# A change to a kernel

A Trainium2 kernel in raw Bass. Each change is traced through the code before it is run; then its result is given, and at the end why.

## The inputs

From the reference program:

~~~python
D_MODEL = 1024
BATCH = 1
SEQ = 512
DEPTH = 2
DEC_BATCH = 8
DEC_SEQ = 4
PAST_LEN = 2048
PAGE_SIZE = 128
MIX_WIDTH = D_MODEL
HEAD_DIM = 64
GLA_HEADS = 4
GLA_DV = (MIX_WIDTH // 2) // GLA_HEADS
GLA_DK = GLA_DV // 2
GLA_QK_W = GLA_HEADS * GLA_DK
GLA_V_W = GLA_HEADS * GLA_DV
GATE_RANK = 16
GATE_NORM = 16.0
GLA_CHUNK = 64
SWA_HEADS = (MIX_WIDTH - GLA_V_W) // HEAD_DIM
SWA_KV_HEADS = 2
SWA_GROUP = SWA_HEADS // SWA_KV_HEADS
SWA_Q_W = SWA_HEADS * HEAD_DIM
SWA_KV_W = SWA_KV_HEADS * HEAD_DIM
WINDOW = 128
ROT_DIM = HEAD_DIM // 4
ROPE_THETA = 500000.0
D_FF = 2816
EPS = 1e-6
IN_SPLITS = (GLA_QK_W, GLA_QK_W, GLA_V_W, GLA_V_W, GATE_RANK, SWA_Q_W, SWA_KV_W, SWA_KV_W)
IN_WIDTH = 2 * GLA_QK_W + 2 * GLA_V_W + GATE_RANK + SWA_Q_W + 2 * SWA_KV_W
kernel_name = 'hymba_gla_swa_macaron_step'
_drawn_inputs = setup_inputs
def setup_inputs(seed: int = 0) -> dict:
    key = jax.random.key(seed)
    ks = jax.random.split(key, 24)
    f32 = jnp.float32
    win_buf = min(WINDOW, PAST_LEN)
    def nrm(k, shape, scale):
        return jax.random.normal(k, shape, f32) * scale
    def gain(k, shape):
        return 1.0 + 0.02 * jax.random.normal(k, shape, f32)
    return {
        'x_prompt': nrm(ks[0], (BATCH, SEQ, D_MODEL), 1.0),
        'x_sample': nrm(ks[1], (DEC_BATCH, DEC_SEQ, D_MODEL), 1.0),
        'state_gla': nrm(ks[2], (DEPTH, DEC_BATCH, GLA_HEADS, GLA_DK, GLA_DV), 0.5),
        'cache_swa_k': nrm(ks[3], (DEPTH, DEC_BATCH, win_buf, SWA_KV_HEADS, HEAD_DIM), 1.0),
        'cache_swa_v': nrm(ks[4], (DEPTH, DEC_BATCH, win_buf, SWA_KV_HEADS, HEAD_DIM), 1.0),
        'norm_ffn1': gain(ks[5], (DEPTH, D_MODEL)),
        'w_ffn1_gu': nrm(ks[6], (DEPTH, D_MODEL, 2 * D_FF), D_MODEL ** -0.5),
        'w_ffn1_down': nrm(ks[7], (DEPTH, D_FF, D_MODEL), D_FF ** -0.5),
        'norm_mix': gain(ks[8], (DEPTH, D_MODEL)),
        'w_in': nrm(ks[9], (DEPTH, D_MODEL, IN_WIDTH), D_MODEL ** -0.5),
        'w_gate_up': nrm(ks[10], (DEPTH, GATE_RANK, GLA_QK_W), GATE_RANK ** -0.5),
        'b_gate': nrm(ks[11], (DEPTH, GLA_QK_W), 0.1),
        'gla_norm': gain(ks[12], (DEPTH, GLA_V_W)),
        'attn_sinks': nrm(ks[13], (DEPTH, SWA_HEADS), 0.5),
        'swa_norm': gain(ks[14], (DEPTH, SWA_Q_W)),
        'w_out': nrm(ks[15], (DEPTH, MIX_WIDTH, D_MODEL), MIX_WIDTH ** -0.5),
        'norm_ffn2': gain(ks[16], (DEPTH, D_MODEL)),
        'w_ffn2_gu': nrm(ks[17], (DEPTH, D_MODEL, 2 * D_FF), D_MODEL ** -0.5),
        'w_ffn2_down': nrm(ks[18], (DEPTH, D_FF, D_MODEL), D_FF ** -0.5),
        'norm_final': gain(ks[19], (D_MODEL,)),
    }
def setup_inputs(seed=0):
    import zlib
    import numpy as np
    out = dict(_drawn_inputs(seed))
    spreads = {}
    factors = {'norm_ffn1': 3.562,
     'gla_norm': 20.95,
     'attn_sinks': 4.601,
     'swa_norm': 12.931,
     'norm_ffn2': 6.334,
     'norm_final': 7.98}
    for name, (base, spread) in spreads.items():
        noise = np.random.default_rng([zlib.crc32(name.encode()), seed]).standard_normal(out[name].shape)
        drawn = base * np.exp(spread * noise) if base else spread * noise
        out[name] = __import__('jax').numpy.asarray(drawn.astype(out[name].dtype))
    for name, factor in factors.items():
        out[name] = (out[name] * factor).astype(out[name].dtype)
    return out
~~~

## The kernel

This version passes the check below. Parts that the changes do not touch are left out, as marked.

~~~python
from contextlib import ExitStack
import numpy as np
import concourse.bass as bass
from concourse import mybir
F32 = mybir.dt.float32
F32R = mybir.dt.float32r
I32 = mybir.dt.int32
ALU = mybir.AluOpType
ACT = mybir.ActivationFunctionType
AX_X = mybir.AxisListType.X
P = 128
D = 1024
DEPTH = 2
SEQ = 512
NB = 8
NT = 4
SAMP = NB * NT
T = SEQ + SAMP
TH = T // 2
KT = D // P
D_FF = 2816
FT = D_FF // P
WIN = 128
HD = 64
PAST = 2048
EPS = 1e-6
CHUNK = 64
NCHK = SEQ // CHUNK
NBLK = SEQ // WIN
GH = 4
DN_CH = -(-FT // KT)
CH_GU = 2 * FT
CH_FFN = CH_GU + KT * DN_CH
RING = 4
RAW = 2
IN_TILES = ["kS", "vS", "qS0", "qS1", "qS2", "qS3", "a", "kG0", "kG1", "qG0", "qG1",
            "vG0", "vG1", "vG2", "vG3", "rG0", "rG1", "rG2", "rG3"]
CH_IN = len(IN_TILES) + 1
CH_MIX = CH_IN + KT
CH_LAYER = 2 * CH_FFN + CH_MIX
CH_ALL = DEPTH * CH_LAYER + RING
assert CH_LAYER % RING == 0 and CH_IN % RING == 0
JOBS = ["kS", "vS", "qS0", "qS1", "qS2", "qS3", "a", "kG0", "z0", "kG1", "z1", "qG0", "qG1",
        "vG0", "vG1", "vG2", "vG3", "rG0", "rG1", "rG2", "squares", "rG3"] + [f"out{n}" for n in range(KT)]
UNITS = [(b, jj) for jj in range(2) for b in range(NBLK)]
def in_chunk(name):
    c = 0
    for n in IN_TILES:
        if n == name:
            return c
        c += 2 if n == "a" else 1
    raise KeyError(name)
def job_pair(i):
    return 2 if i == 2 else i % 2
def mixer_steps():
    n = len(UNITS)
    slot = {1: [("rope", 0)],
            2: [("vstr", 0), ("rope", 1), ("scan", 0)],
            3: [("rope", 2)],
            4: [("rope", 3)],
            6: [("rope", 4)],
            7: [("samp_q", 0)],
            10: [("gatef", 0), ("gatef", 1)],
            11: [("gate", 0)],
            12: [("decay", 0)],
            13: [("vtr", 0), ("keys", 0), ("gate", 1)],
            14: [("vtr", 1), ("decay", 1), ("samp_s", 0), ("nrm", n)],
            15: [("vtr", 2), ("keys", 1), ("samp_t", 0), ("kltr", 0), ("load_s0", 0)],
            16: [("samp_o", 0), ("store_kv", 0), ("kltr", 1), ("kltr", 2), ("vtr", 3),
                 ("vtr", 4), ("gs_att", 0)],
            17: [("gs_o", 0), ("att", 0), ("kv", 0), ("kv", 1)] + [("ssq", j) for j in range(4)],
            18: [("att", 1), ("o", 0), ("kv", 2), ("kv", 3), ("gs_kv", 0), ("gs_kv", 1), ("s_add", 0)],
            19: [("att", 2), ("o", 1), ("kv", 4), ("kv", 5), ("gs_kv", 2), ("gs_kv", 3)],
            20: [("s_norm", 0), ("smix", 0), ("smix", 1)],
            21: [("att", 3), ("smix", 2), ("o", 2), ("kv", 6), ("kv", 7), ("smix", 3)] +
                [("silu", j) for j in range(4)] + [("gs_kv", 4)],
            22: [("o", 3)] + [("gsq", h) for h in range(GH)] + [("gs_kv", 5), ("gs_kv", 6)],
            23: [("gss", 0), ("gs_kv", 7), ("store", 0)],
            24: [("gbc", 0), ("gbc", 1), ("gmix", 0)],
            25: [("gmix", 1), ("gbc", 2)],
            26: [("gbc", 3), ("gmix", 2)],
            27: [("gmix", 3)]}
    unit_slots = [4, 5, 6, 7, 9, 11, 12, 13, 14, 15]
    steps = [("load", 0)]
    for i, name in enumerate(JOBS):
        steps.append(("in", i))
        if i == 0:
            steps.append(("norm", 0))
        if name != "squares":
            steps.append(("evac", i))
        mine = slot.get(i, [])
        if i in unit_slots:
            u = unit_slots.index(i)
            steps += [("pv", u - 2)] * (0 <= u - 2 < n)
            steps += [x for x in mine if x[0] == "vtr"]
            steps += [("score", u)] * (0 <= u < n)
            steps += [("ptr", u - 1)] * (0 <= u - 1 < n)
            steps += [x for x in mine if x[0] in ("rope", "samp_q", "gate", "decay", "keys")]
            steps += [("nrm", u)] * (0 <= u < n)
            mine = [x for x in mine if x not in steps]
        steps += mine
    return steps
def trunk(nc, xT, stream, gains, lparams, wa2, cos_t, sin_t, swa_mask, samp_mask, gla_mask,
          glas_mask, bmask, ident_d, s0_d, kc_d, vc_d, y_d, s_p_d, kv_p_d, s_s_d, k_s_d, v_s_d):
    U = T * 4
    base = -(-nc.sbuf_base // 64) * 64
    plan = {"at": base}
    def sb(name, shape, dt=F32, at=None):
        size = int(np.prod(shape[1:])) * 4
        if at is None:
            at = plan["at"]
            plan["at"] += -(-size // 64) * 64
        return nc.alloc_sbuf_tensor_at(name, list(shape), dt, offset=at)
    ctx = ExitStack()
    with ctx:
        x = sb("x", [P, KT, T])
        h_hi = sb("h_hi", [P, KT, T], F32R)
# ... lines 118 to 124 left out
        rs = sb("rs", [P, T])
# ... lines 126 to 132 left out
        lp = sb("lp", [P, 44])
# ... lines 134 to 137 left out
        g_first = sb("g_first", [P, KT])
# ... lines 139 to 141 left out
        LG, BG, GG, SG, SK, SKS = 0, 24, 26, 30, 34, 42
        def mx(name, shape, off, dt=F32):
            assert off + int(np.prod(shape[1:])) * 4 <= 2 * FT * U, name
            return sb(name, shape, dt, at=arena + off)
# ... lines 146 to 193 left out
        ps = ctx.enter_context(nc.psum_tensor("ps", [P, 8, 512], F32))
        def pair(i):
            return ps[:, 2 * i:2 * i + 2, 0:TH]
        def halves(ap):
            return ap.rearrange("p (h n) -> p h n", h=2)
        def s_tile(u):
            return (g_buf, sq_buf)[u % 2][:, :, :].rearrange("p a n -> p (a n)")[:, 0:1024]
        def unit_rows(u):
            if u == len(UNITS):
                return [(g, slice(g * 512, g * 512 + WIN + SAMP)) for g in range(2)]
            return [(a, slice(a * 256 + (0 if UNITS[u][0] else WIN), (a + 1) * 256)) for a in range(4)]
        p_t = a_buf[:, :, :].rearrange("p a n -> p (a n)")
        def sq_tile(j):
            return (g_buf, sq_buf)[j // 2][:, j % 2, :]
        def go_out():
            return ps[:, 6, 0:4 * SAMP].rearrange("p (h b g t) -> p h b g t", h=2, b=NB, g=2)
        def mixed(k):
            hi, lo = (mixS_hi, mixS_lo) if k < 4 else (mixG_hi, mixG_lo)
            return hi[:, k % 4, :], lo[:, k % 4, :]
        def sem(name):
            return ctx.enter_context(nc.semaphore(name))
        raw_loaded = [sem(f"raw_loaded{i}") for i in range(RAW)]
        hi_ready = sem("hi_ready")
        lo_ready = sem("lo_ready")
        chunk_done = sem("chunk_done")
        gate_scaled = sem("gate_scaled")
        silu_done = sem("silu_done")
        up_used = sem("up_used")
        act_ready = sem("act_ready")
        down_used = sem("down_used")
        x_ready = sem("x_ready")
        sq_ready = sem("sq_ready")
        h_ready = sem("h_ready")
        h_step = sem("h_step")
        ssum_ready = sem("ssum_ready")
        norm_summed = sem("norm_summed")
        norm_root = sem("norm_root")
        rs_ready = sem("rs_ready")
        lp_loaded = sem("lp_loaded")
        x_loaded = [sem(f"x_loaded{n}") for n in range(KT)]
        start_loaded = sem("start_loaded")
        ones_set = sem("ones_set")
        eps_set = sem("eps_set")
        y_ready = sem("y_ready")
        y_stored = sem("y_stored")
        caches_moved = sem("caches_moved")
        mixer_left = sem("mixer_left")
        m_names = ["loaded", "s0_loaded", "stored", "kv_stored", "in_done", "in_used", "v_step", "a_step",
                   "roped", "vst_done", "vst_out", "score_done", "masked", "statted", "exped",
                   "normed", "ptr_done", "pt_out", "pv_done", "attn_out", "z_logged", "z_summed",
                   "z_exped", "kl_diff", "kl_exped", "kl_made", "kltr_done", "kl_out", "vtr_done",
                   "v_out", "ss_done", "q_set", "st_done", "st_out", "so_done", "so_out",
                   "att_done", "att_out", "kv_done", "state_made", "o_done", "o_out", "ga_done",
                   "ga_out", "go_done", "go_out", "klm_made", "gkv_done", "gkv_used", "r_silu",
                   "gsq", "gss_done", "g_root", "g_recip", "gbc_done", "ssq", "s_added", "ssum_done", "s_root", "q_paired",
                   "mix_made", "mix_high", "mix_ready", "kb_made"]
        m = {n: sem("m_" + n) for n in m_names}
        first, last = m[m_names[0]].num, m[m_names[-1]].num
        m_range = range(min(first, last), max(first, last) + 1)
        assert len(m_range) == len(m_names)
        STEPS = mixer_steps()
        def earlier(pos, step):
            return sum(x[0] == step for x in STEPS[:pos])
        B_STEPS = 2 * KT - 2
        N_LOADS = 9
        block = ctx.enter_context(nc.Block())
        @block.sync
        def _(sp):
            with sp.Fori(0, CH_ALL // RING) as i:
                for q in range(RING):
                    sp.wait_ge(lo_ready, i * RING + (q + 1 - RAW + RING))
                    sp.dma_start(w_raw[:, q % RAW, :], stream[i * RING + q]).then_inc(raw_loaded[q % RAW], 16)
            for n in range(KT):
                sp.wait_ge(y_ready, n + 1)
                sp.dma_start(y_d[:, n, :], x[:, n, :]).then_inc(y_stored, 16)
            sp.wait_ge(y_stored, KT * 16)
            sp.wait_ge(caches_moved, DEPTH * 32)
        @block.gpsimd
        def _(pool):
            pool.memset(ones[:, :], 1.0).then_inc(ones_set, 1)
            pool.sem_inc(lo_ready, RING)
            with pool.Fori(0, CH_ALL // RING) as i:
                for q in range(RING):
                    pool.wait_ge(hi_ready, i * RING + (q + 1))
                    pool.tensor_tensor(w_lo[:, q, :], w_raw[:, q % RAW, :], w_hi[:, q, :].bitcast(F32),
                                       ALU.subtract).then_inc(lo_ready, 1)
        @block.tensor
        def _(pe):
            pe.sem_inc(chunk_done, RING)
            def product(dst, slot, col, rhs_hi, rhs_lo, first, last):
                cols = slice(col, col + P)
                for w, r in ((w_hi, rhs_hi), (w_lo, rhs_hi), (w_hi, rhs_lo)):
                    for hf in range(2):
                        ins = pe.matmul(dst[:, hf, :], w[:, slot, cols], r[:, hf * TH:(hf + 1) * TH],
                                        start=first and w is w_hi and r is rhs_hi,
                                        stop=last and r is rhs_lo)
                return ins
            def model_tile(dst, chunk, slot, hb=None):
                pe.wait_ge(lo_ready, chunk + (1 + RING))
                for k in range(KT):
                    if hb is not None and k >= 5:
                        pe.wait_ge(h_ready, hb + (k + 1))
                    ins = product(dst, slot, k * P, h_hi[:, k, :], h_lo[:, k, :], k == 0, k == KT - 1)
                return ins
            def norm_sum(phase):
                pe.wait_ge(ssum_ready, phase + 1)
                square_sum(pair(3), ssum).then_inc(norm_summed, 1)
            def ffn_half(l, half):
                ch = l * CH_LAYER + half * (CH_FFN + CH_MIX)
                fb = l * (2 * FT) + half * FT
                hb = l * (3 * KT) + half * 2 * KT
                pe.wait_ge(h_ready, hb + 5)
                for q in range(4):
                    if q == 3:
                        pe.wait_ge(norm_root, l * 3 + (half * 2 + 1))
                    model_tile(pair(q), ch + q, q, hb if q == 0 else None).then_inc(chunk_done, 1)
                    if q == 0:
                        norm_sum(l * 3 + half * 2)
                with pe.Fori(1, FT // 2) as i:
                    for q in range(4):
                        pe.wait_ge(up_used if q % 2 else gate_scaled, i * 2 + (fb + (q // 2 - 1)))
                        model_tile(pair(q), i * 4 + (ch + q), q).then_inc(chunk_done, 1)
                with pe.Fori(0, KT // 4) as i:
                    for q in range(4):
                        pe.wait_ge(up_used if q % 2 else gate_scaled, fb + (FT - 1 + q // 2))
                        pe.wait_ge(down_used, i * 4 + (l * (2 * KT) + (half * KT + q + 1)))
                        for c in range(DN_CH):
                            s = (q * DN_CH + c) % RING
                            pe.wait_ge(lo_ready, i * (4 * DN_CH) + (ch + (CH_GU + q * DN_CH + c + 1 + RING)))
                            for k in range(c * KT, min(FT, (c + 1) * KT)):
                                if q == 0 and k >= FT - 4:
                                    pe.wait_ge(act_ready, fb + (k + 1))
                                ins = product(pair(q), s, (k - c * KT) * P, act_hi[:, k, :],
                                              act_lo[:, k, :], k == 0, k == FT - 1)
                            ins.then_inc(chunk_done, 1)
            def output_half(ch, half, n, dst):
                c = CH_IN + half * 4 + n // 2
                pe.wait_ge(lo_ready, ch + (c + 1 + RING))
                for k in range(4):
                    if n == 0:
                        pe.wait_ge(m["mix_ready"], half * 4 + k + 1)
                    ins = product(dst, c % RING, (n % 2 * 4 + k) * P, *mixed(half * 4 + k),
                                  k == 0, k == 3)
                ins.then_inc(chunk_done if n % 2 else m["in_done"], 1)
            def square_sum(dst, squares):
                for hf in range(2):
                    ins = pe.matmul(dst[:, hf, :], ones[:, :], squares[:, hf * TH:(hf + 1) * TH],
                                    start=True, stop=True)
                return ins
            def mixer(l):
                ch = l * CH_LAYER + CH_FFN
                hb = l * (3 * KT) + KT
                for pos, (step, i) in enumerate(STEPS):
                    if step == "in":
                        name = JOBS[i]
                        if i == 0:
                            pe.wait_ge(h_ready, hb + 6)
                        if i >= 3:
                            pe.wait_ge(m["in_used"], i - 1)
                        dst = pair(job_pair(i))
                        if name == "squares":
                            pe.wait_ge(m["s_added"], 1)
                            ins = square_sum(dst, sq_tile(0))
# ... lines 357 to 384 left out
                    elif step == "vstr":
                        pe.wait_ge(m["in_used"], 2)
                        pe.wait_ge(norm_root, l * 3 + 2)
                        for tb in range(5):
                            w = P if tb < 4 else SAMP
# ... lines 390 to 601 left out
                for n in range(KT):
                    if n >= 4:
                        pe.wait_ge(x_ready, l * (3 * KT) + (KT + n - 3))
                    output_half(ch, 1, n, pair(n % 4))
            pe.wait_ge(ones_set, 1)
            pe.wait_ge(start_loaded, 32)
            with pe.Fori(0, DEPTH) as l:
                ffn_half(l, 0)
                mixer(l)
                ffn_half(l, 1)
            pe.wait_ge(h_ready, DEPTH * 3 * KT + KT)
            norm_sum(DEPTH * 3)
        @block.scalar
        def _(act):
            def high_part(g, q):
                act.wait_ge(raw_loaded[q % RAW], g[1])
                act.wait_ge(chunk_done, g[0] + 1)
                act.activation(w_hi[:, q % RING, :], w_raw[:, q % RAW, :], ACT.Copy).then_inc(hi_ready, 1)
            def chunk(l, c, i=None, per=0):
                n, r = l * CH_LAYER + c, l * (CH_LAYER // RAW * 16) + (c // RAW + 1) * 16
                if i is not None:
                    n, r = n + i * per, r + i * (per // RAW * 16)
                return n, r
            def square(l, p, n):
                act.wait_ge(x_ready, l * (3 * KT) + (p * KT + n + 1))
                dst = ssum[:, :] if n == 0 else sq_buf[:, n % 2, :]
                act.activation(dst, x[:, n, :], ACT.Square).then_inc(sq_ready, 1)
            def root(phase):
                act.wait_ge(norm_summed, phase + 1)
                act.activation(halves(rs[:, :]), pair(3), ACT.Sqrt, bias=eps[:, :],
                               scale=1.0 / D).then_inc(norm_root, 1)
            def ffn_half(l, half):
                c0 = half * (CH_FFN + CH_MIX)
                fb = l * (2 * FT) + half * FT
                high_part(chunk(l, c0 + RING), 0)
                root(l * 3 + half * 2)
                for q in range(1, 4):
                    high_part(chunk(l, c0 + RING + q), q)
                    if q % 2:
                        silu(fb + q // 2, q // 2)
                with act.Fori(1, FT // 2) as i:
                    for q in range(4):
                        high_part(chunk(l, c0 + RING + q, i, 4), q)
                        if q % 2:
                            silu(i * 2 + (fb + q // 2), q // 2)
                for n in range(KT):
                    for c in range(DN_CH):
                        high_part(chunk(l, c0 + CH_GU + n * DN_CH + c + RING), n * DN_CH + c)
                    square(l, half * 2, n)
            def silu(f, q):
                act.wait_ge(gate_scaled, f + 1)
                act.activation(g_buf[:, q, :], g_buf[:, q, :], ACT.Silu).then_inc(silu_done, 1)
            def mixer(l):
                c0 = CH_FFN
                steps = [0]
                def link(ins):
                    steps[0] += 1
                    ins.then_inc(m["a_step"], 1)
                    act.wait_ge(m["a_step"], steps[0])
                for pos, (step, i) in enumerate(STEPS):
# ... lines 662 to 684 left out
                    elif step == "vstr":
                        act.wait_ge(m["vst_done"], 1)
                        act.activation(vs_tok[:, 0:4, :], ps[:, 6, :].rearrange("p (b n) -> p b n", b=4),
                                       ACT.Copy).then_inc(m["vst_out"], 1)
                        act.activation(vs_tok[0:SAMP, 4, :], ps[0:SAMP, 7, 0:P],
                                       ACT.Copy).then_inc(m["vst_out"], 1)
                    elif step in ("score", "samp_s"):
                        u = i if step == "score" else len(UNITS)
# ... lines 693 to 700 left out
                    elif step == "ptr":
# ... lines 702 to 705 left out
                        act.activation(p_t[:, 0:1024].rearrange("p (a n) -> p a n", a=4)[:, :, o:256],
                                       ps[:, 6:8, :].rearrange("p b n -> p (b n)")
                                       .rearrange("p (a n) -> p a n", a=4)[:, :, o:256],
                                       ACT.Copy).then_inc(m["pt_out"], 1)
                    elif step == "samp_t":
                        act.wait_ge(m["st_done"], 1)
                        act.wait_ge(m["pv_done"], len(UNITS))
                        act.activation(p_t[:, 0:256], ps[:, 6, 0:256], ACT.Copy).then_inc(m["st_out"], 1)
                        act.activation(p_t[0:SAMP, 256:512], ps[0:SAMP, 6, 256:512],
                                       ACT.Copy).then_inc(m["st_out"], 1)
                    elif step == "gatef":
                        z = (t1, shuf)[i]
# ... lines 718 to 722 left out
                    elif step == "gate":
                        act.wait_ge(m["z_summed"], i + 1)
                        act.activation((t1, shuf)[i][:, :], t3[:, :], ACT.Exp, scale=1.0 / 16)
                        act.activation((t2, t4)[i][:, :], t3[:, :], ACT.Exp, scale=-1.0 / 16).then_inc(m["z_exped"], 1)
                    elif step == "decay":
                        z = (t1, shuf)[i]
                        act.wait_ge(m["kl_diff"], i + 1)
                        act.activation(z[:, :], z[:, :], ACT.Exp, scale=1.0 / 16).then_inc(m["kl_exped"], 1)
                    elif step == "vtr":
                        act.wait_ge(m["vtr_done"], i + 1)
                        if i < 4:
                            act.activation(v_tok[:, 0:4, i * P:(i + 1) * P],
                                           ps[:, 6 if i == 3 else 7, :].rearrange("p (b n) -> p b n", b=4),
                                           ACT.Copy).then_inc(m["v_out"], 1)
                        else:
                            act.activation(v_tok[0:SAMP, 4, :], ps[0:SAMP, 7, :],
                                           ACT.Copy).then_inc(m["v_out"], 1)
                    elif step == "kltr":
                        act.wait_ge(m["kltr_done"], i + 1)
                        if i < 2:
                            act.activation(klT[:, 0:4, i * P:(i + 1) * P],
                                           ps[:, 4 + i, :].rearrange("p (b n) -> p b n", b=4),
                                           ACT.Copy).then_inc(m["kl_out"], 1)
                        else:
                            act.activation(klT[0:SAMP, 4, :], ps[0:SAMP, 4, 0:2 * P],
                                           ACT.Copy).then_inc(m["kl_out"], 1)
                    elif step == "load_s0":
                        act.wait_ge(m["ss_done"], 1)
# ... lines 751 to 761 left out
                    elif step == "s_norm":
                        act.wait_ge(m["ssum_done"], 1)
                        act.activation(halves(sq_tile(0)), pair(job_pair(JOBS.index("squares"))), ACT.Sqrt,
                                       bias=eps[:, :], scale=1.0 / (4 * P)).then_inc(m["s_root"], 1)
                    elif step == "gss":
                        act.wait_ge(m["gss_done"], 1)
                        act.activation(rt[:, 0:16], ps[:, 4, 0:16], ACT.Sqrt, bias=eps[:, :],
                                       scale=1.0 / P).then_inc(m["g_root"], 1)
                        act.activation(rt[0:SAMP, 16:20], ps[0:SAMP, 4, 16:20], ACT.Sqrt,
                                       bias=eps[0:SAMP, :], scale=1.0 / P).then_inc(m["g_root"], 1)
                    elif step in ("smix", "gmix"):
                        k = i + (4 if step == "gmix" else 0)
                        act.wait_ge(m["mix_made"], k + 1)
                        src = qS[:, i, :] if step == "smix" else a_buf[:, i % 2, :]
                        act.activation(mixed(k)[0], src, ACT.Copy).then_inc(m["mix_high"], 1)
                    elif step == "o":
                        act.wait_ge(m["o_done"], i + 1)
                        for hh in range(2):
                            ins = act.activation(
                                oG[:, hh:4:2, i * P:(i + 1) * P],
                                ps[:, 6 + hh, 0:256].rearrange("p (h n) -> p h n", h=2),
                                ACT.Copy)
                        ins.then_inc(m["o_out"], 1)
                    elif step == "gs_o":
                        act.wait_ge(m["go_done"], 1)
                        for hh in range(2):
                            ins = act.activation(oG[:, hh:4:2, SEQ:T].rearrange("p h (b t) -> p h b t", t=NT),
                                                 go_out()[:, :, :, hh, :], ACT.Copy)
                        ins.then_inc(m["go_out"], 1)
                    elif step == "store_kv":
# ... lines 792 to 804 left out
                for n in range(KT):
                    if n % 2:
                        high_part(chunk(l, c0 + CH_IN + 4 + n // 2 + RING), n // 2)
                    if n == KT - 1:
                        act.wait_ge(m["stored"], 32)
                        act.sem_inc(mixer_left, 1)
                    square(l, 1, n)
            act.dma_start(g_first[:, :], gains).then_inc(lp_loaded, 16)
            for n in range(KT):
                act.dma_start(x[:, n, :], xT[:, n, :]).then_inc(x_loaded[n], 16)
            act.dma_start(ident[:, :], ident_d).then_inc(start_loaded, 16)
            act.dma_start(bm[:, :], bmask).then_inc(start_loaded, 16)
            for n in range(KT):
                if n % 2 == 0:
                    q = n // 2
                    act.wait_ge(raw_loaded[q % RAW], (q // RAW + 1) * 16)
                    act.wait_ge(chunk_done, q + 1)
                    act.activation(w_hi[:, q, :], w_raw[:, q % RAW, :], ACT.Copy).then_inc(hi_ready, 1)
                dst = ssum[:, :] if n == 0 else sq_buf[:, n % 2, :]
                if n >= 3:
                    act.wait_ge(h_step, 2 * n - 2)
                act.wait_ge(x_loaded[n], 16)
                act.activation(dst, x[:, n, :], ACT.Square).then_inc(sq_ready, 1)
            act.wait_ge(eps_set, 1)
            with act.Fori(0, DEPTH) as l:
                act.wait_ge(h_ready, l * (3 * KT) + KT)
                act.dma_start(lp[:, :], lparams[l]).then_inc(lp_loaded, 16)
                ffn_half(l, 0)
                mixer(l)
                ffn_half(l, 1)
            root(DEPTH * 3)
        @block.vector
        def _(dve):
            def rope_swap():
                return [8 + i if i < 8 else i - 8 if i < 16 else i for i in range(32)]
            def new_h(n, gain, step, squares):
                dve.tensor_scalar(h_hi[:, n, :], x[:, n, :], gain, None, ALU.mult).then_inc(h_step, 1)
                k = n + max(n - 2, 0) + 1
                dve.wait_ge(h_step, step + k)
                dve.scalar_tensor_tensor(out=h_lo[:, n, :], in0=x[:, n, :], scalar=gain,
                                         in1=h_hi[:, n, :].bitcast(F32), op0=ALU.mult,
                                         op1=ALU.subtract).then_inc(h_ready, 1)
                if n >= 2:
                    add_square(n - 1, squares + n, h_step)
                if n == KT - 1:
                    dve.wait_ge(h_step, step + (k + 1))
                    add_square(n, squares + KT, ssum_ready)
            def add_square(n, squares, out_sem):
                dve.wait_ge(sq_ready, squares)
                dve.tensor_tensor(ssum[:, :], ssum[:, :], sq_buf[:, n % 2, :], ALU.add).then_inc(out_sem, 1)
            def scale_ready(phase):
                dve.wait_ge(norm_root, phase + 1)
                dve.reciprocal(rs[:, :], rs[:, :]).then_inc(rs_ready, 1)
            def boundary(l, p, evacuate):
                for n in range(KT):
                    evacuate(n)
                    dve.wait_ge(x_ready, l * (3 * KT) + (p * KT + n + 1))
                    if n == 0:
                        dve.wait_ge(lp_loaded, l * 16 + 32)
                    new_h(n, lp[:, LG + p * KT + n:LG + p * KT + n + 1], l * (3 * B_STEPS) + (p + 1) * B_STEPS,
                          l * (3 * KT) + (p + 1) * KT)
            def ffn_half(l, half):
                cb = l * CH_LAYER + half * (CH_FFN + CH_MIX)
                fb = l * (2 * FT) + half * FT
                scale_ready(l * 3 + half * 2)
                with dve.Fori(0, FT // 2) as i:
                    for q in range(2):
                        if q == 0:
                            dve.wait_ge(rs_ready, l * 3 + (half * 2 + 1))
                        dve.wait_ge(chunk_done, i * 4 + (cb + 2 * q + 1 + RING))
                        dve.tensor_tensor(halves(g_buf[:, q, :]), pair(2 * q), halves(rs[:, :]),
                                          ALU.mult).then_inc(gate_scaled, 1)
                        dve.wait_ge(chunk_done, i * 4 + (cb + 2 * q + 2 + RING))
                        dve.wait_ge(silu_done, i * 2 + (fb + q + 1))
                        dve.tensor_tensor(halves(act_hi[:, i * 2 + q, :]), pair(2 * q + 1),
                                          halves(g_buf[:, q, :]), ALU.mult)
                        dve.tensor_tensor(halves(a_buf[:, q, :]), pair(2 * q + 1),
                                          halves(g_buf[:, q, :]), ALU.mult).then_inc(up_used, 1)
                        dve.wait_ge(up_used, i * 2 + (fb + q + 1))
                        dve.tensor_tensor(act_lo[:, i * 2 + q, :], a_buf[:, q, :],
                                          act_hi[:, i * 2 + q, :].bitcast(F32),
                                          ALU.subtract).then_inc(act_ready, 1)
                def evacuate(n):
                    dve.wait_ge(chunk_done, cb + (CH_GU + DN_CH * (n + 1) + RING))
                    dve.scalar_tensor_tensor(out=halves(a_buf[:, n % 2, :]), in0=pair(n % 4), scalar=0.5,
                                             in1=halves(rs[:, :]), op0=ALU.mult,
                                             op1=ALU.mult).then_inc(down_used, 1)
                    dve.wait_ge(down_used, l * (2 * KT) + (half * KT + n + 1 + 4))
                    dve.tensor_tensor(x[:, n, :], x[:, n, :], a_buf[:, n % 2, :], ALU.add).then_inc(x_ready, 1)
                boundary(l, half * 2, evacuate)
            def mixer(l):
                cb = l * CH_LAYER + CH_FFN
                steps = [0]
                def link(ins):
                    steps[0] += 1
                    ins.then_inc(m["v_step"], 1)
                    dve.wait_ge(m["v_step"], steps[0])
                def stats(u, src, mask, n, w, o, sink):
                    s = s_tile(u).rearrange("p (a n) -> p a n", a=n)[:, :, o:o + w]
                    dve.scalar_tensor_tensor(out=s, in0=src, scalar=HD ** -0.5,
                                             in1=mask.unsqueeze(1).to_broadcast([P, n, w]),
                                             op0=ALU.mult, op1=ALU.add).then_inc(m["masked"], 1)
                    dve.wait_ge(m["masked"], u + 1)
                    q = st[:, u % 2, :]
                    link(dve.tensor_reduce(q[:, 0:n], s, AX_X, ALU.max, negate=True))
                    link(dve.tensor_tensor(q[:, 4:4 + n], q[:, 0:n], nsk[:, sink:sink + n], ALU.min))
                    dve.tensor_tensor(q[:, 8:8 + n], q[:, 4:4 + n], lp[:, SK + sink:SK + sink + n],
                                      ALU.add).then_inc(m["statted"], 1)
                def out_done(half, n):
                    if n % 2:
                        dve.wait_ge(chunk_done, cb + (CH_IN + half * 4 + n // 2 + 1 + RING))
                    else:
                        dve.wait_ge(m["in_done"], 2 + half * 4 + n // 2 + 1)
                def low_part(k, full):
                    dve.wait_ge(m["mix_high"], k + 1)
                    if k == 0:
                        dve.wait_ge(m["kv_stored"], 32)
                    hi, lo = mixed(k)
                    dve.tensor_tensor(lo, full, hi.bitcast(F32),
                                      ALU.subtract).then_inc(m["mix_ready"], 1)
                def klm_mask(b):
                    if b >= 2:
                        dve.wait_ge(m["gkv_done"], b - 1)
                    dve.tensor_scalar(klm[0:SAMP, b % 2, :], klT[0:SAMP, 4, :], bm[0:SAMP, b:b + 1], None,
                                      ALU.mult).then_inc(m["klm_made"], 1)
                for pos, (step, i) in enumerate(STEPS):
                    if step == "load":
# ... lines 932 to 934 left out
                    elif step == "norm":
                        scale_ready(l * 3 + 1)
                        dve.wait_ge(rs_ready, l * 3 + 2)
                    elif step == "scan":
                        link(dve.memset(ssum[:, :], 1.0))
                        link(dve.memset(ssum[:, 0:SEQ].rearrange("p (c n) -> p c n", n=CHUNK)[:, :, 0:1], 0.0))
                        link(dve.memset(ssum[:, SEQ:T].rearrange("p (c n) -> p c n", n=NT)[:, :, 0:1], 0.0))
                    elif step == "evac":
# ... lines 943 to 950 left out
                        if name[0] == "z":
                            pr = int(name[1])
                            dve.wait_ge(m["in_done"], pr + 1)
                            dve.tensor_scalar(halves((t1, shuf)[pr][:, :]), src, lp[:, BG + pr:BG + pr + 1],
                                              None, ALU.add).then_inc(m["in_used"], 1)
                            continue
                        c = in_chunk(name) + (1 if name == "a" else 0)
# ... lines 958 to 1043 left out
                    elif step == "keys":
# ... lines 1045 to 1048 left out
                        dve.wait_ge(m["kl_made"], i + 1)
                        dve.tensor_tensor(kG[:, i, :], kG[:, i, :], (t2, t4)[i][:, :], ALU.mult).then_inc(m["kb_made"], 1)
                    elif step == "kv":
                        dve.wait_ge(m["kv_done"], i + 1)
# ... lines 1053 to 1105 left out
                    elif step == "gss":
                        dve.wait_ge(m["g_root"], 2)
                        dve.reciprocal(rt[:, 0:16], rt[:, 0:16]).then_inc(m["g_recip"], 1)
                        dve.reciprocal(rt[0:SAMP, 16:20], rt[0:SAMP, 16:20]).then_inc(m["g_recip"], 1)
                    elif step == "s_add":
                        dve.wait_ge(m["ssq"], 4)
# ... lines 1112 to 1114 left out
                    elif step == "s_norm":
                        dve.wait_ge(m["s_root"], 1)
                        dve.reciprocal(sq_tile(0), sq_tile(0)).then_inc(m["in_used"], 1)
                        dve.wait_ge(m["in_used"], JOBS.index("squares") + 1)
                    elif step == "smix":
                        dve.scalar_tensor_tensor(out=qS[:, i, :], in0=qS[:, i, :],
                                                 scalar=lp[:, SG + i:SG + i + 1], in1=sq_tile(0),
                                                 op0=ALU.mult, op1=ALU.mult).then_inc(m["mix_made"], 1)
                        if i:
                            low_part(i - 1, qS[:, i - 1, :])
                        if i == 3:
                            low_part(3, qS[:, 3, :])
                    elif step == "gmix":
                        dve.wait_ge(m["gbc_done"], i + 1)
                        link(dve.scalar_tensor_tensor(out=oG[:, i, :], in0=oG[:, i, :],
                                                      scalar=lp[:, GG + i:GG + i + 1],
                                                      in1=ps[:, 4 + 2 * (i % 2):6 + 2 * (i % 2), :]
                                                      .rearrange("p b n -> p (b n)")[:, 0:T],
                                                      op0=ALU.mult, op1=ALU.mult))
                        dve.wait_ge(m["r_silu"], i + 1)
                        dve.tensor_tensor(a_buf[:, i % 2, :], oG[:, i, :], rG[:, i, :],
                                          ALU.mult).then_inc(m["mix_made"], 1)
                        if i:
                            low_part(3 + i, a_buf[:, (i - 1) % 2, :])
                        if i == GH - 1:
                            low_part(7, a_buf[:, i % 2, :])
                dve.wait_ge(m["in_used"], len(JOBS))
                def evacuate(n):
                    out_done(1, n)
                    dve.tensor_tensor(halves(x[:, n, :]), pair(n % 4), halves(x[:, n, :]),
                                      ALU.add).then_inc(x_ready, 1)
                boundary(l, 1, evacuate)
                dve.wait_ge(mixer_left, l + 1)
                link(dve.memset(st[:, 0, 0:1], 0.0))
                dve.sem_clear(m_range)
            dve.sem_inc(down_used, 4)
            dve.memset(eps[:, :], EPS).then_inc(eps_set, 1)
            dve.wait_ge(lp_loaded, 16)
            for n in range(KT):
                dve.wait_ge(x_loaded[n], 16)
                new_h(n, g_first[:, n:n + 1], 0, 0)
            with dve.Fori(0, DEPTH) as l:
                ffn_half(l, 0)
                mixer(l)
                ffn_half(l, 1)
            scale_ready(DEPTH * 3)
            dve.wait_ge(rs_ready, DEPTH * 3 + 1)
            for n in range(KT):
                g = LG + 2 * KT + n
                dve.scalar_tensor_tensor(out=x[:, n, :], in0=x[:, n, :], scalar=lp[:, g:g + 1],
                                         in1=rs[:, :], op0=ALU.mult, op1=ALU.mult).then_inc(y_ready, 1)
def constants():
    half = HD // 8
    inv = np.power(np.float32(500000.0), -np.arange(half, dtype=np.float32) * np.float32(2.0 / (2 * half)))
    pos = np.concatenate([np.arange(SEQ), np.tile(PAST + np.arange(NT), NB)]).astype(np.float32)
    ang = (pos[:, None] * inv[None, :].astype(np.float32)).astype(np.float32).T
    cos_t, sin_t = np.ones((2, HD, T), np.float32), np.zeros((2, HD, T), np.float32)
    cos_t[:, 0:half], cos_t[:, half:2 * half] = np.cos(ang), np.cos(ang)
    sin_t[:, 0:half], sin_t[:, half:2 * half] = -np.sin(ang), np.sin(ang)
    q, k = np.arange(P)[:, None], np.arange(P)[None, :]
    low = np.float32(-1e30)
    swa = np.where(np.concatenate([k > q, k <= q], 1), np.float32(0), low)
    b, t = np.arange(P)[:, None] // 16, np.arange(P)[:, None] % NT
    new = np.arange(SAMP)[None, :]
    samp = np.where(np.concatenate([k > t, (new // NT == b) & (new % NT <= t)], 1), np.float32(0), low)
    gla = ((q <= k) & (q // CHUNK == k // CHUNK)).astype(np.int32)
    glas = ((q // NT == new // NT) & (q <= new)).astype(np.int32)
    bm = (q // NT == np.arange(NB)[None, :]).astype(np.float32)
    return {"cos_t": cos_t.reshape(P, T), "sin_t": sin_t.reshape(P, T), "swa_mask": swa, "samp_mask": samp,
            "gla_mask": gla, "glas_mask": glas, "bmask": bm, "ident_d": np.eye(P, dtype=np.float32)}
def weight_stream(w):
    out = np.zeros((CH_ALL, P, KT * P), np.float32)
    def gate_up(a):
        return a.reshape(KT, P, 2, FT, P).transpose(3, 2, 1, 0, 4).reshape(CH_GU, P, KT * P)
    def down(a, dst):
        a = a.reshape(FT, P, KT, P).transpose(2, 1, 0, 3).reshape(KT, P, FT * P)
        for c in range(DN_CH):
            n = min(KT * P, FT * P - c * KT * P)
            dst[c::DN_CH, :, 0:n] = a[:, :, c * KT * P:c * KT * P + n]
    def tile(a):
        return a.reshape(KT, P, -1).transpose(1, 0, 2)
    starts = {"qG": 0, "kG": 256, "vG": 512, "rG": 1024, "a": 1536, "qS": 1552, "kS": 2064, "vS": 2192}
    for l in range(DEPTH):
        o = l * CH_LAYER
        for half, n in enumerate(("1", "2")):
# ... lines 1200 to 1223 left out
def kernel(**inputs):
# ... lines 1225 to 1227 left out
    def feat(v):
        return v.reshape(-1, P).T
# ... lines 1230 to 1257 left out
    aps = {k: nc.dram_tensor(k, v.shape, mybir.dt.from_np(v.dtype), kind="ExternalInput").ap()
           for k, v in arrays.items()}
    aps |= {k: nc.dram_tensor(k, v, F32, kind="ExternalOutput").ap() for k, v in outs.items()}
# ... lines 1261 to 1273 left out
~~~

## The check

Each version is built for the chip and then run in the instruction-level simulator with its race detector on. The run must end, and the outputs must be finite and agree with the reference within bounds. A version can fail by a data race, a semaphore race, a deadlock, NaN or inf, wrong values, a read of memory that it has not written, or a refusal by the build. The simulator fills memory that was never written with NaN and refuses most reads of bytes that still belong to an earlier tile.

## Change 1, to the kernel above

~~~diff
--- before.py
+++ after.py
@@ -224,7 +224,10 @@
         x_ready = sem("x_ready")
         sq_ready = sem("sq_ready")
         h_ready = sem("h_ready")
-        h_step = sem("h_step")
+        h_high = sem("h_high")
+        sq_added = sem("sq_added")
+        y_gained = sem("y_gained")
+        rs_copied = sem("rs_copied")
         ssum_ready = sem("ssum_ready")
         norm_summed = sem("norm_summed")
         norm_root = sem("norm_root")
@@ -234,7 +237,7 @@
         start_loaded = sem("start_loaded")
         ones_set = sem("ones_set")
         eps_set = sem("eps_set")
-        y_ready = sem("y_ready")
+        y_ready = [sem(f"y_ready{n}") for n in range(KT)]
         y_stored = sem("y_stored")
         caches_moved = sem("caches_moved")
         mixer_left = sem("mixer_left")
@@ -254,7 +257,8 @@
         STEPS = mixer_steps()
         def earlier(pos, step):
             return sum(x[0] == step for x in STEPS[:pos])
-        B_STEPS = 2 * KT - 2
+        SQ_ADDS = KT - 2
+        Y_POOL = (1, 4, 7)
         N_LOADS = 9
         block = ctx.enter_context(nc.Block())
         @block.sync
@@ -264,7 +268,7 @@
                     sp.wait_ge(lo_ready, i * RING + (q + 1 - RAW + RING))
                     sp.dma_start(w_raw[:, q % RAW, :], stream[i * RING + q]).then_inc(raw_loaded[q % RAW], 16)
             for n in range(KT):
-                sp.wait_ge(y_ready, n + 1)
+                sp.wait_ge(y_ready[n], 1)
                 sp.dma_start(y_d[:, n, :], x[:, n, :]).then_inc(y_stored, 16)
             sp.wait_ge(y_stored, KT * 16)
             sp.wait_ge(caches_moved, DEPTH * 32)
@@ -277,6 +281,10 @@
                     pool.wait_ge(hi_ready, i * RING + (q + 1))
                     pool.tensor_tensor(w_lo[:, q, :], w_raw[:, q % RAW, :], w_hi[:, q, :].bitcast(F32),
                                        ALU.subtract).then_inc(lo_ready, 1)
+            pool.wait_ge(rs_copied, 1)
+            for n in Y_POOL:
+                pool.wait_ge(y_gained, n + 1)
+                pool.tensor_tensor(x[:, n, :], x[:, n, :], rs[:, :], ALU.mult).then_inc(y_ready[n], 1)
         @block.tensor
         def _(pe):
             pe.sem_inc(chunk_done, RING)
@@ -291,7 +299,7 @@
             def model_tile(dst, chunk, slot, hb=None):
                 pe.wait_ge(lo_ready, chunk + (1 + RING))
                 for k in range(KT):
-                    if hb is not None and k >= 5:
+                    if hb is not None:
                         pe.wait_ge(h_ready, hb + (k + 1))
                     ins = product(dst, slot, k * P, h_hi[:, k, :], h_lo[:, k, :], k == 0, k == KT - 1)
                 return ins
@@ -302,8 +310,10 @@
                 ch = l * CH_LAYER + half * (CH_FFN + CH_MIX)
                 fb = l * (2 * FT) + half * FT
                 hb = l * (3 * KT) + half * 2 * KT
-                pe.wait_ge(h_ready, hb + 5)
+                pe.wait_ge(h_ready, hb + (5 if half else 1))
                 for q in range(4):
+                    if half == 0:
+                        pe.wait_ge(down_used, l * (2 * KT) + (q + 1))
                     if q == 3:
                         pe.wait_ge(norm_root, l * 3 + (half * 2 + 1))
                     model_tile(pair(q), ch + q, q, hb if q == 0 else None).then_inc(chunk_done, 1)
@@ -624,8 +634,11 @@
                 return n, r
             def square(l, p, n):
                 act.wait_ge(x_ready, l * (3 * KT) + (p * KT + n + 1))
+                high_h(n, lp[:, LG + p * KT + n:LG + p * KT + n + 1])
                 dst = ssum[:, :] if n == 0 else sq_buf[:, n % 2, :]
                 act.activation(dst, x[:, n, :], ACT.Square).then_inc(sq_ready, 1)
+            def high_h(n, gain):
+                act.activation(h_hi[:, n, :], x[:, n, :], ACT.Copy, scale=gain).then_inc(h_high, 1)
             def root(phase):
                 act.wait_ge(norm_summed, phase + 1)
                 act.activation(halves(rs[:, :]), pair(3), ACT.Sqrt, bias=eps[:, :],
@@ -821,33 +834,45 @@
                     act.wait_ge(chunk_done, q + 1)
                     act.activation(w_hi[:, q, :], w_raw[:, q % RAW, :], ACT.Copy).then_inc(hi_ready, 1)
                 dst = ssum[:, :] if n == 0 else sq_buf[:, n % 2, :]
+                if n == 0:
+                    act.wait_ge(lp_loaded, 16)
                 if n >= 3:
-                    act.wait_ge(h_step, 2 * n - 2)
+                    act.wait_ge(sq_added, n - 2)
                 act.wait_ge(x_loaded[n], 16)
+                high_h(n, g_first[:, n:n + 1])
                 act.activation(dst, x[:, n, :], ACT.Square).then_inc(sq_ready, 1)
             act.wait_ge(eps_set, 1)
             with act.Fori(0, DEPTH) as l:
                 act.wait_ge(h_ready, l * (3 * KT) + KT)
                 act.dma_start(lp[:, :], lparams[l]).then_inc(lp_loaded, 16)
+                act.wait_ge(lp_loaded, l * 16 + 32)
                 ffn_half(l, 0)
                 mixer(l)
                 ffn_half(l, 1)
-            root(DEPTH * 3)
+            for n in range(KT):
+                if n == 3:
+                    act.wait_ge(h_ready, DEPTH * 3 * KT + KT)
+                if n == 6:
+                    root(DEPTH * 3)
+                g = LG + 2 * KT + n
+                act.activation(x[:, n, :], x[:, n, :], ACT.Copy, scale=lp[:, g:g + 1]).then_inc(y_gained, 1)
+            act.wait_ge(rs_ready, DEPTH * 3 + 1)
+            act.activation(halves(rs[:, :]), pair(3), ACT.Copy).then_inc(rs_copied, 1)
         @block.vector
         def _(dve):
             def rope_swap():
                 return [8 + i if i < 8 else i - 8 if i < 16 else i for i in range(32)]
-            def new_h(n, gain, step, squares):
-                dve.tensor_scalar(h_hi[:, n, :], x[:, n, :], gain, None, ALU.mult).then_inc(h_step, 1)
-                k = n + max(n - 2, 0) + 1
-                dve.wait_ge(h_step, step + k)
+            def new_h(n, gain, adds, squares):
+                dve.wait_ge(h_high, squares + n + 1)
                 dve.scalar_tensor_tensor(out=h_lo[:, n, :], in0=x[:, n, :], scalar=gain,
                                          in1=h_hi[:, n, :].bitcast(F32), op0=ALU.mult,
                                          op1=ALU.subtract).then_inc(h_ready, 1)
                 if n >= 2:
-                    add_square(n - 1, squares + n, h_step)
+                    if n >= 3:
+                        dve.wait_ge(sq_added, adds + (n - 2))
+                    add_square(n - 1, squares + n, sq_added)
                 if n == KT - 1:
-                    dve.wait_ge(h_step, step + (k + 1))
+                    dve.wait_ge(sq_added, adds + (n - 1))
                     add_square(n, squares + KT, ssum_ready)
             def add_square(n, squares, out_sem):
                 dve.wait_ge(sq_ready, squares)
@@ -861,7 +886,7 @@
                     dve.wait_ge(x_ready, l * (3 * KT) + (p * KT + n + 1))
                     if n == 0:
                         dve.wait_ge(lp_loaded, l * 16 + 32)
-                    new_h(n, lp[:, LG + p * KT + n:LG + p * KT + n + 1], l * (3 * B_STEPS) + (p + 1) * B_STEPS,
+                    new_h(n, lp[:, LG + p * KT + n:LG + p * KT + n + 1], l * (3 * SQ_ADDS) + (p + 1) * SQ_ADDS,
                           l * (3 * KT) + (p + 1) * KT)
             def ffn_half(l, half):
                 cb = l * CH_LAYER + half * (CH_FFN + CH_MIX)
@@ -1149,20 +1174,20 @@
                 dve.sem_clear(m_range)
             dve.sem_inc(down_used, 4)
             dve.memset(eps[:, :], EPS).then_inc(eps_set, 1)
-            dve.wait_ge(lp_loaded, 16)
             for n in range(KT):
-                dve.wait_ge(x_loaded[n], 16)
                 new_h(n, g_first[:, n:n + 1], 0, 0)
             with dve.Fori(0, DEPTH) as l:
                 ffn_half(l, 0)
                 mixer(l)
                 ffn_half(l, 1)
-            scale_ready(DEPTH * 3)
+            dve.wait_ge(norm_root, DEPTH * 3 + 1)
+            dve.reciprocal(pair(3), halves(rs[:, :])).then_inc(rs_ready, 1)
             dve.wait_ge(rs_ready, DEPTH * 3 + 1)
             for n in range(KT):
-                g = LG + 2 * KT + n
-                dve.scalar_tensor_tensor(out=x[:, n, :], in0=x[:, n, :], scalar=lp[:, g:g + 1],
-                                         in1=rs[:, :], op0=ALU.mult, op1=ALU.mult).then_inc(y_ready, 1)
+                if n not in Y_POOL:
+                    dve.wait_ge(y_gained, n + 1)
+                    dve.tensor_tensor(halves(x[:, n, :]), pair(3), halves(x[:, n, :]),
+                                      ALU.mult).then_inc(y_ready[n], 1)
 def constants():
     half = HD // 8
     inv = np.power(np.float32(500000.0), -np.arange(half, dtype=np.float32) * np.float32(2.0 / (2 * half)))
~~~

### Trace

1. Hunks in order.
 - Semaphores: `h_step` goes; `h_high`, `sq_added`, `y_gained`, `rs_copied` come; `y_ready` becomes eight.
 - `SQ_ADDS` = 6 replaces `B_STEPS` = 14. `Y_POOL` = (1, 4, 7).
 - SP waits on `y_ready[n]`.
 - Pool multiplies x tiles 1, 4, 7 by `rs`.
 - PE waits for `h_ready` per k, starts half 0 at `hb + 1`, and adds `down_used` waits.
 - ACT writes `h_hi` through `high_h`, waits for `lp`, applies the final gain into x, and copies banks 6 and 7 to `rs`.
 - DVE `new_h` loses its `h_hi` write. The last reciprocal goes to `pair(3)`, and DVE finishes x tiles 0, 2, 3, 5, 6.

2. `h_high` counts. The opening loop gives 1 to 8, and DVE waits `squares + n + 1` with `squares` = 0. Boundary p of layer l waits `l*24 + (p+1)*8 + n + 1`. Layer 0, p=0, n=0 gives 9; layer 1, p=2, n=7 gives 24+24+8 = 56. ACT has incremented 8 + 6*8 = 56 times by then. The counts agree.

3. `sq_added` counts. `new_h(n)` increments it for n = 2..7, six times. At n=3 DVE waits `adds + 1`, at n=7 `adds + 5`, then `adds + 6` before the last add into `ssum`. The bases are 6, 12, 18 in layer 0 and 24, 30, 36 in layer 1. Each equals the increments made before it, so each read of `ssum` follows the previous write by a wait. At n=2 the prior writer is ACT's square 0, covered by `sq_ready >= 2`.

4. `sq_buf` reuse in the opening loop. Square n overwrites the slot of square n-2, which the add numbered n-2 consumes. ACT waits `sq_added, n - 2`: n=3 waits 1, n=7 waits 5. The add that supplies 5 is in `new_h(6)` and needs `h_high >= 7` and `sq_ready >= 6`, both issued before ACT reaches n=7. There is no cycle. At boundaries, `x_ready` for n is incremented by DVE after `new_h(n-1)` in its strict FIFO, which covers the slot.

5. Do the opening reads of x and `g_first` on DVE still have order? Its waits on `x_loaded` and `lp_loaded` are gone. ACT waits `lp_loaded, 16` and `x_loaded[n], 16` before `high_h(n)`, and DVE waits on that instruction's increment, so the order reaches DVE through `h_high`.

6. Can ACT overwrite `h_hi[n]` while PE reads it? For p=0 and p=2 ACT waits for `x_ready`. That follows `chunk_done` of a down tile, issued after every gate and up tile; the Trainium skill's tensor page says matmuls complete in program order. For p=1 the output products likewise follow the input ones. DVE's old reads of `h_hi` precede its `x_ready` instruction. The mixer's omitted lines may use `h_hi` otherwise; they are not judged.

7. Gain operand. At l=1 ACT reloads `lp` after `h_ready >= 32`, reached when the last `new_h` of layer 0 is over, hence after `high_h` too. ACT then waits `l*16 + 32` = 48, which is 16 for `g_first` plus two loads. ACTIVATE takes a `[P,1]` scale; `w_hi` is already rounded to F32R by the same ACT Copy, so `h_hi` rounds the same way and `h_lo` takes the remainder.

8. New cycle at a boundary? DVE `new_h(n)` waits for ACT square n, ACT first waits through `high_part` for tile n's chunks, and PE waits for the evacuation of tile n-4. Each arrow points to n or lower. At n=7 in the mixer ACT also waits `stored, 32`, which needs no `new_h(7)`. No cycle shows.

9. PE's early start. At l=1, `h_ready` 25 is the first tile of p=2. The write of `pair(0)` waits `down_used` 16+1 = 17. The seed is 4, half 0 gives 8 more, so 17 is the fifth evacuation of half 1, n=4, which read `pair(0)`. q=1 waits 18 for n=5, q=2 19, q=3 20 for n=7. At l=0 the values 1 to 4 are met by `sem_inc(down_used, 4)`. `norm_sum` writes `pair(3)` after `model_tile` q=0 waited for all eight `h_ready`, so evacuation n=7 is done. Half 1 keeps `hb + 5`, which implies the evacuation of `pair(0)`.

10. The ending, ACT in-place gain on x. For n = 0, 1, 2 ACT has already passed `x_ready` for n=7, incremented after DVE's `new_h(0..6)`. Tiles 3 and up wait `h_ready` 2*24+8 = 56. ACT's own Square reads are over by the same waits, and tile 7's by `root`'s wait for `norm_summed`. `root` at n=6 overwrites `rs` after the last evacuation. All are ordered.

11. `rs` and `pair(3)`. PE writes `pair(3)`, `root` reads it, DVE waits `norm_root` 7 and writes the fp32 reciprocal there: legal width, and root's read is over. `rs_ready` becomes 7, as both waiters expect. ACT overwrites `rs` only after DVE's reciprocal read it. Pool waits `rs_copied`, reads SBUF only, and waits `y_gained` 2, 5, 8. Each `y_ready[n]` has one writer: Pool for 1, 4, 7, DVE for the rest. SP waits 1 on each.

12. After `rs_ready` 7, ACT reads banks 6 and 7 in the copy to `rs`, and DVE reads the same banks in its first multiply, with `y_gained >= 1` long met. Nothing separates them. The bytes are only read, so values cannot depend on order. The Trainium skill's PSUM page, however, says a ScalarE read beside a VectorE read of one bank and quadrant raises a collision on silicon. Whether the simulator's detector counts two reads is not shown; its usual subject is a pair with a write. This stays open as a risk.

13. Operands. DVE's multiply has one PSUM input and one SBUF input; x is written at fp32. Ten net extra semaphores beside roughly a hundred named ones stay under the 256 on the core, of which some are reserved. `m_range` stays contiguous because the additions precede the `m_names`.

14. Weighing. All counts and overwrites close. The riskiest new write is ACT's into `h_hi`, closed by `act.wait_ge(x_ready, ...)` in `square`. What remains is the concurrent read of banks 6 and 7 at the end: a conflict only if reads alone are counted. The forecast is a pass, with that bank conflict as the main alternative.

Verdict before the run: it passes the check (chance of passing: 62 in 100).

### Result

The version failed with a data race.

~~~text
PsumBankConflict: PSUM bank conflict (core 0): DVE READ(ps) and the earlier Activation READ(ps) both use PSUM bank 6, partitions 0-31, and nothing orders them: the earlier instruction is Activation instruction #809 and engine DVE is only synchronized with Activation instructions through #806.
Prior Instruction I-5576 : ACT Activation wait:S[rs_ready]>=7 out=[dt.float32@rs_57_set:[[544, 128], [1, 544]]] in=[dt.float32@ps_set+3072:[[4096, 128], [512, 2], [1, 272]], 0, 1, 0] func=ActivationFunctionType.Copy  update:S[rs_copied]++1
Current Instruction I-6724 : DVE TensorTensor wait:S[y_gained]>=1 out=[dt.float32@x_49_set:[[4352, 128], [1, 544]]] in=[dt.float32@ps_set+3072:[[4096, 128], [512, 2], [1, 272]], dt.float32@x_49_set:[[4352, 128], [1, 544]]] op=AluOpType.mult  update:S[y_ready0]++1
~~~

## Trying a fix

Step 12 names it: Activation #809 (I-5576, the copy updating `rs_copied`) and DVE's I-6724 both read bank 6 from `pair(3)`. DVE is ordered only through #806. A repair must put DVE's multiplies after that copy; waiting on `rs_copied` does so.

~~~diff
--- before.py
+++ after.py
@@ -1184,4 +1184,5 @@
             dve.reciprocal(pair(3), halves(rs[:, :])).then_inc(rs_ready, 1)
             dve.wait_ge(rs_ready, DEPTH * 3 + 1)
+            dve.wait_ge(rs_copied, 1)
             for n in range(KT):
                 if n not in Y_POOL:
~~~

ACT's copy is its last read of `pair(3)`, and its `rs_copied` increment now precedes every DVE multiply, covering banks 6 and 7. No cycle forms: the copy waits for `rs_ready` 7, which the reciprocal supplies before DVE waits. `rs_copied` reaches 1 once, and two engines may wait for it. The remaining risk is a later fault in Pool's multiplies or SP's stores that the first one hid; their counts close, so a pass is likely. Chance of passing: 91 in 100.

The patched version passed the check.

The run confirms the cause and that no second fault was hidden behind it in the simulator; the patched version was not run on a chip. The added wait cures the fault, since every DVE multiply now follows ACT's copy. It gives up the overlap of that copy with DVE's first multiplies and keeps the rest of the change. The `rs_ready` wait beside it is now implied by `rs_copied`. The try's "must" was too strict: making ACT's copy wait for DVE's last multiply would also separate the reads. The printed lines show no other place to mend.

## Why change 1 failed

Two engines' accesses to one PSUM bank and quadrant conflict when nothing keeps them apart in time, reads against reads included, by the message and the Trainium skill's PSUM page. Before the change the reciprocal stayed in `rs`, so the final multiplies read SBUF only. The result on a chip could be wrong: that page measured such paired reads raising the collision and mostly returning wrong data when the streams overlap, and one semaphore starts both here. This kernel on a chip: not run.

The trace in hindsight. Step 12 found the exact pair, "Nothing separates them", and cited the page that calls it a collision. It then weakened the finding with "The bytes are only read, so values cannot depend on order" and "its usual subject is a pair with a write". The first is false on silicon: the page says colliding readers mostly get wrong data. The second was assumed without support. Step 14 then ranked a certain unordered conflict below a pass.

The printed code and text were enough to find the conflict. That the check fails a PSUM bank conflict between two reads, as a data race, is shown only by the result.

Step 11 is sound about bytes, but it closed `rs` and `pair(3)` by overwrites and left the shared read to step 12. The counts recompute: 56 for `h_high`, 17 as the fifth evacuation of half 1, and ten extra semaphores. The patched version leaves all of them unchanged.

To carry over. When a change parks a shared value in PSUM and lets ScalarE and VectorE both read it after one semaphore, look for a wait between the two reads. For one bank and quadrant, two reads by different engines need ordering just as a read and a write do, whether or not they touch the same bytes.
